# A change to a kernel

A Trainium2 kernel in Tile for eight cores. Each change is traced through the code before it is run; then its result is given, and at the end why.

## The inputs

From the reference program:

~~~python
D_MODEL = 1024
BATCH = 1
SEQ = 1024
DEPTH = 1
DEC_BATCH = 1
DEC_SEQ = 512
PAST_LEN = 128
ATTN_WIDTH = D_MODEL // 2
CONV_WIDTH = D_MODEL - ATTN_WIDTH
HEAD_DIM = 64
N_HEADS = ATTN_WIDTH // HEAD_DIM
N_KV_HEADS = 2
KV_GROUP = N_HEADS // N_KV_HEADS
KV_WIDTH = N_KV_HEADS * HEAD_DIM
IN_WIDTH = ATTN_WIDTH + 2 * KV_WIDTH + 2 * CONV_WIDTH
CONV_K = 31
GRID_W = 64
ROPE_THETA = 10000.0
AXIS_DIM = HEAD_DIM // 2
Q_BLOCK = 128
N_EXPERTS = 16
EXPERT_FF = 2 * D_MODEL
CAPACITY_FACTOR = 2
EPS = 1e-6
kernel_name = "hymba_attn_conformer_ec_moe_encoder"
_drawn_inputs = setup_float32
def setup_float32(seed: int = 0) -> dict:
    key = jax.random.key(0)
    ks = jax.random.split(key, 20)
    f32 = jnp.float32
    def nrm(k, shape, scale):
        return jax.random.normal(k, shape, f32) * scale
    def gain(k, shape):
        return 1.0 + 0.02 * jax.random.normal(k, shape, f32)
    return {
        "x_prompt": nrm(ks[0], (BATCH, SEQ, D_MODEL), 1.0),
        "x_sample": nrm(ks[1], (DEC_BATCH, DEC_SEQ, D_MODEL), 1.0),
        "attn_norm_g": gain(ks[2], (DEPTH, D_MODEL)),
        "w_in": nrm(ks[3], (DEPTH, D_MODEL, IN_WIDTH), D_MODEL ** -0.5),
        "q_norm_g": gain(ks[4], (DEPTH, HEAD_DIM)),
        "k_norm_g": gain(ks[5], (DEPTH, HEAD_DIM)),
        "conv_dw_w": nrm(ks[6], (DEPTH, CONV_K, CONV_WIDTH), CONV_K ** -0.5),
        "conv_dw_b": nrm(ks[7], (DEPTH, CONV_WIDTH), 0.02),
        "conv_ln_g": gain(ks[8], (DEPTH, CONV_WIDTH)),
        "conv_ln_b": nrm(ks[9], (DEPTH, CONV_WIDTH), 0.02),
        "attn_out_g": gain(ks[10], (DEPTH, ATTN_WIDTH)),
        "conv_out_g": gain(ks[11], (DEPTH, CONV_WIDTH)),
        "w_out": nrm(ks[12], (DEPTH, D_MODEL, D_MODEL), D_MODEL ** -0.5),
        "ffn_norm_g": gain(ks[13], (DEPTH, D_MODEL)),
        "w_router": nrm(ks[14], (DEPTH, D_MODEL, N_EXPERTS), D_MODEL ** -0.5),
        "w_gate": nrm(ks[15], (DEPTH, N_EXPERTS, D_MODEL, EXPERT_FF), D_MODEL ** -0.5),
        "w_up": nrm(ks[16], (DEPTH, N_EXPERTS, D_MODEL, EXPERT_FF), D_MODEL ** -0.5),
        "w_down": nrm(ks[17], (DEPTH, N_EXPERTS, EXPERT_FF, D_MODEL), EXPERT_FF ** -0.5),
    }
def setup_float32(seed=0):
    import zlib
    import numpy as np
    out = dict(_drawn_inputs(seed))
    spreads = {}
    factors = {'q_norm_g': 4.269,
     'k_norm_g': 3.853,
     'conv_ln_g': 4.043,
     'conv_ln_b': 4.695,
     'attn_out_g': 4.389,
     'conv_out_g': 4.23,
     'ffn_norm_g': 4.272}
    for name, (base, spread) in spreads.items():
        noise = np.random.default_rng([zlib.crc32(name.encode()), seed]).standard_normal(out[name].shape)
        drawn = base * np.exp(spread * noise) if base else spread * noise
        out[name] = __import__('jax').numpy.asarray(drawn.astype(out[name].dtype))
    for name, factor in factors.items():
        out[name] = (out[name] * factor).astype(out[name].dtype)
    return out
def setup_inputs():
    return {k: jnp.asarray(v).astype(jnp.bfloat16) for k, v in setup_float32(0).items()}
~~~

## The kernel

This version passes the check below. Parts that the changes do not touch are left out, as marked.

~~~python
import contextlib
import numpy as np
import concourse.bass as bass
import concourse.tile as tile
from concourse import mybir
F32 = mybir.dt.float32
BF = mybir.dt.bfloat16
FP = mybir.dt.float16
ACT = mybir.ActivationFunctionType
ALU = mybir.AluOpType
AX = mybir.AxisListType
ET = mybir.EngineType
GRP = [list(range(8))]
EPS = 1e-6
ALL8 = ("core_a", "core_b", "hbm")
KB = 1024
def input_shard_spec():
    return {
        "w_gate": (None, ALL8, None, None),
        "w_up": (None, ALL8, None, None),
        "w_down": (None, ALL8, None, None),
    }
def _rope_table():
    n = 1024
    row = np.repeat(np.arange(n // 64, dtype=np.float64), 64)
    col = np.tile(np.arange(64, dtype=np.float64), n // 64)
    inv = 10000.0 ** (-np.arange(0, 32, 2, dtype=np.float64) / 32)
    ang = np.concatenate([row[:, None] * inv, col[:, None] * inv], axis=-1)
    c, s = np.cos(ang), np.sin(ang)
    t = np.zeros((n, 128), np.float32)
# ... lines 31 to 35 left out
def _tables():
    p = np.arange(128)
    eye = np.eye(128, dtype=np.float32)
    iota = np.tile(p.astype(np.float32), (128, 1))
    i32 = (p[:, None] % 32 == np.arange(32)[None, :]).astype(np.float32)
    sel = np.zeros((128, 4, 8), np.float32)
    for j in range(4):
        for t in range(8):
            sel[4 * t + j, j, t] = 1.0
    c16 = np.concatenate([eye, iota, i32, sel.reshape(128, 32), p[:, None] + 128.0 * np.arange(8), np.tile(128.0 * (7 - np.arange(8)), (128, 1))], axis=1).astype(np.float16)
    tri = np.where(p[None, :] > p[:, None], 1e-37, 0.0).astype(np.float32)
    pair = (p[:, None] % 64 == p[None, :] % 64).astype(np.float32)
    c32 = np.concatenate([eye, tri, pair, np.ones((128, 128), np.float32)], axis=1)
    pc = np.zeros((8, 128, 8 + 256), np.float32)
    rope = _rope_table()
    for c in range(8):
# ... lines 52 to 64 left out
        pc[c, 64:128, 136:264] = rope[c * 64:(c + 1) * 64]
    return c16, c32, pc, np.arange(1024, dtype=np.float16)[None]
def kernel(tc, ins, outs):
    nc = tc.nc
# ... lines 69 to 76 left out
    with contextlib.ExitStack() as st:
        RG = st.enter_context(tc.tile_pool(name="RG", bufs=1))
        cst = st.enter_context(tc.tile_pool(name="cst", bufs=1))
        f2 = st.enter_context(tc.tile_pool(name="f2", bufs=8))
        sm = st.enter_context(tc.tile_pool(name="sm", bufs=4))
        ps = st.enter_context(tc.tile_pool(name="ps", bufs=8, space=bass.MemoryType.PSUM))
        dr = st.enter_context(tc.tile_pool(name="dr", bufs=1, space=bass.MemoryType.DRAM))
        st.enter_context(tc.manual_schedule(engines={ET.PE, ET.SP}))
        def R(shape, dt, name, kb):
            return RG.tile(shape, dt, name=name, offset=int(kb * KB))
        def T2(shape, dt, name):
            return f2.tile(shape, dt, name=name, tag="f2")
        def PS(shape, dt, name):
            return ps.tile(shape, dt, name=name, tag="b")
        def S(shape, name, dt=F32):
            n = int(np.prod(shape[1:])) * mybir.dt.size(dt)
            tag = 32 if n <= 32 else 64 if n <= 64 else 1024 if n > 512 else 512
            return sm.tile(shape, dt, name=name, tag=f"s{tag}", bufs=(24 if tag == 32 else 4))
        def rsq(out, ss, scale, eps, cols):
            t = S([128, cols], "rsq_t")
            p0 = out.start_partition()
            p = out.shape[0]
            tv = t[p0:p0 + p]
            pool.tensor_scalar(tv, ss, scale, eps, op0=ALU.mult, op1=ALU.add)
            pool.tensor_tensor(out, tv, nhalf[p0:p0 + p, 0:cols], op=ALU.pow)
# ... lines 102 to 106 left out
        c16 = cst.tile([128, 336], FP, name="c16")
        act.dma_start(out=c16[:], in_=c16_t[:, :])
        gx = cst.tile([128, 8], BF, name="gx")
        act.dma_start(out=gx[:], in_=ins["attn_norm_g"][0, :].rearrange("(k p) -> p k", p=128), allow_slow_non_contiguous=True)
        qkg = cst.tile([128, 2, 64], BF, name="qkg")
# ... lines 112 to 115 left out
        pcs = cst.tile([128, 264], F32, name="pcs")
# ... lines 117 to 127 left out
        c32 = cst.tile([128, 512], F32, name="c32")
# ... lines 129 to 137 left out
        dwb = cst.tile([128, 4], BF, name="dwb")
# ... lines 139 to 144 left out
        wr = cst.tile([128, 8, 16], BF, name="wr")
        sp.dma_start(out=wr[:], in_=ins["w_router"][0].rearrange("(k p) e -> p k e", p=128))
        wo = R([128, 8, 1024], BF, "wo", 124)
        def load_wo(k, n):
            sp.dma_start(out=wo[:, k:k + n], in_=ins["w_out"][0].rearrange("(k p) c -> p k c", p=128)[:, k:k + n])
        io = cst.tile([128, 1024], FP, name="io")
# ... lines 151 to 156 left out
        nhalf = cst.tile([128, 8], F32, name="nhalf")
        pool.memset(nhalf[:], -0.5)
        ones = cst.tile([128, 1], FP, name="ones")
        pool.memset(ones[:], 1.0)
        wch = {}
        ORDER = [(k, c) for c in range(4) for k in "gu"] + [("d", c) for c in range(4)]
        def load_chunk(e, i):
            kind, c = ORDER[i]
            t = R([128, 4096], BF, f"w{kind}{e}{c}", 8 * i)
            if kind == "d":
                v = t[:].rearrange("p (k c) -> p k c", k=16)
                src = ins["w_down"][0, e].rearrange("(k p) c -> p k c", p=128)[:, :, c * 256:(c + 1) * 256]
            else:
                v = t[:].rearrange("p (k c) -> p k c", k=8)
                w = ins["w_gate"] if kind == "g" else ins["w_up"]
                src = w[0, e].rearrange("(k p) c -> p k c", p=128)[:, :, c * 512:(c + 1) * 512]
            sp.dma_start(out=v, in_=src)
            wch[(e, kind, c)] = v
        identb = cst.tile([128, 128], BF, name="identb")
        dve.tensor_copy(identb[:], ident)
        gxf = cst.tile([128, 8], F32, name="gxf")
        dve.tensor_copy(gxf[:], gx[:])
        xT = R([128, 8, 2, 256], FP, "xT", 140)
        xn_ss = cst.tile([128, 4], F32, name="xn_ss")
        xn_rs = cst.tile([128, 4], F32, name="xn_rs")
        pts = [PS([128, 4, 256], BF, "pt") for _ in range(2)]
        def x_split(ti, xt):
            for k in range(8):
                pe.transpose(pts[k // 4][:, k % 4, ti * 128:(ti + 1) * 128], xt[:, k * 128:(k + 1) * 128], identb[:])
            for k in range(8):
                p = pts[k // 4][:, k % 4, ti * 128:(ti + 1) * 128]
                o = xT[:, k, :, ti * 128:(ti + 1) * 128]
                act.activation(o[:, 0, :], p, ACT.Copy, scale=gxf[:, k:k + 1])
                dve.scalar_tensor_tensor(o[:, 1, :], p, gxf[:, k:k + 1], o[:, 0, :], op0=ALU.mult, op1=ALU.subtract)
        ms = cst.tile([128, 4], F32, name="ms")
        eq = cst.tile([128, 2, 4], F32, name="eq")
        def x_norm(i, xt):
            junk = T2([128, 1024], BF, "junk")
            act.activation(junk[:], xt[:], ACT.Square, accum_out=xn_ss[:, i:i + 1])
            pool.tensor_scalar(ms[:, i:i + 1], xn_ss[:, i:i + 1], 1.0 / 1024, EPS, op0=ALU.mult, op1=ALU.add)
            pool.tensor_tensor(xn_rs[:, i:i + 1], ms[:, i:i + 1], nhalf[:, 0:1], op=ALU.pow)
            if i != 1:
                dve.tensor_scalar(eq[:, 0, i:i + 1], ms[:, i:i + 1], 64 * EPS, None, op0=ALU.mult)
                dve.tensor_scalar(eq[:, 1, i:i + 1], ms[:, i:i + 1], EPS, None, op0=ALU.mult)
        x_norm(0, x0)
        x_split(0, x0)
        rt = []
        for s in range(2):
            rp = ropes[s]
            t = cst.tile([128, 2, 2, 64], F32, name=f"rt{s}")
# ... lines 207 to 215 left out
        def rope(src, rows, nh, j, s, out, rs):
            T = rows.stop - rows.start
            raw = T2([128, nh * 64], F32, "raw")
            act.copy(raw[rows], src)
            r3 = raw[rows].rearrange("p (h d) -> p h d", d=64)
            t1 = T2([128, nh, 64], F32, "t1")
            dve.tensor_tensor(t1[rows], src.rearrange("p (h d) -> p h d", d=64),
                              rt[s][rows, j, 0, :].unsqueeze(1).to_broadcast([T, nh, 64]), op=ALU.mult)
            t2 = T2([128, nh, 64], F32, "t2")
            v2 = t2[rows].rearrange("p h (d two) -> p h d two", two=2)
            s2 = r3.rearrange("p h (d two) -> p h d two", two=2)
            b2 = rt[s][rows, j, 1, :].rearrange("p (d two) -> p d two", two=2)
            for o, eng in ((0, pool if nh > 2 else dve), (1, dve)):
                eng.tensor_tensor(v2[:, :, :, o], s2[:, :, :, 1 - o],
                                  b2[:, :, o].unsqueeze(1).to_broadcast([T, nh, 32]), op=ALU.mult)
            dve.tensor_tensor(t1[rows], t1[rows], t2[rows], op=ALU.add)
            dve.tensor_tensor(out, t1[rows], rs.unsqueeze(2).to_broadcast([T, nh, 64]), op=ALU.mult)
        KA, KB_, VA, qA, qB = [None] * 2, [None] * 2, [None] * 2, [None] * 2, [None] * 2
        AT = 76
        KA[0] = R([128, 2, 8, 128], FP, "KA0", AT)
# ... lines 236 to 242 left out
        qA[1] = cst.tile([128, 2, 4, 64], FP, name="qA1")
# ... lines 244 to 254 left out
        def k_side(s, src_k, src_v, vrows, T, rsi):
# ... lines 256 to 269 left out
            vs = cst.tile([128, 2, 129], FP, name=f"vs{s}")
# ... lines 271 to 274 left out
        def k_transpose(s, kh, kl, T):
            pka = PS([128, 2, T], FP, "pka")
            pkb = PS([64, 2, T], FP, "pkb")
            for h in range(2):
                pe.transpose(pka[:, h, :], kh[0:T, h, :, :].rearrange("p a d -> p (a d)"), ident[:T, :T])
            for h in range(2):
                pe.transpose(pkb[:, h, :], kl[0:T, h, :], ident[:T, :T])
            ka = R([128, 2, T], FP, f"ksa{s}", 152 + 0.5 * s)
            kb = R([64, 2, T], FP, f"ksb{s}", 153 + 0.5 * s)
            dve.tensor_copy(ka[:], pka[:])
            act.copy(kb[:], pkb[:])
            return ka, kb
        CW = ((0, 160, 128), (160, 96, 64))
        conv_pc = {}
        def conv_proj(s, c):
            lo, w, _ = CW[s]
            pc = PS([128, 2, 256], F32, "pc")
            for j, wt in enumerate((wcv, wcg)):
                n = 0
                for hl in range(2):
                    for k in range(8):
                        pe.matmul(pc[:, j, 0:w], lhsT=wt[:, k, c * 128:(c + 1) * 128], rhs=xT[:, k, hl, lo:lo + w],
                                  start=n == 0, stop=n == 15)
                        n += 1
            conv_pc[s, c] = pc
        Uhl = [R([128, 4, 2, 160], FP, "Uhl0", 148), R([128, 4, 2, 96], FP, "Uhl1", 150.5)]
        ud = [dr.tile([512, 320], FP, name="ud0"), dr.tile([512, 192], FP, name="ud1")]
        USH = [R([128, 16, 316], FP, "USH0", 52), R([128, 16, 188], FP, "USH1", 52 + 10112 / 1024)]
        def glu(s, c):
# ... lines 304 to 312 left out
            dve.scalar_tensor_tensor(u[:], th[:], 1.0, cr[:], op0=ALU.add, op1=ALU.mult)
            for o, i, n in (((16, 0, 144), (0, 144, 16)) if s == 0 else ((0, 0, 96),)):
                act.copy(Uhl[s][:, c, 0, o:o + n], u[:, i:i + n])
                (dve if s == 0 else pool).tensor_tensor(Uhl[s][:, c, 1, o:o + n], u[:, i:i + n], Uhl[s][:, c, 0, o:o + n], op=ALU.subtract)
            sp.dma_start(out=ud[s][c * 128:(c + 1) * 128], in_=Uhl[s][:, c].rearrange("p a t -> p (a t)"))
        def shift(s, c):
            n = 2 * CW[s][1] - 4
            src = ud[s][c * 128:(c + 1) * 128].rearrange("(g c) x -> c g x", c=32)
            for j in range(4):
                sp.dma_start(out=USH[s][32 * j:32 * j + 32, 4 * c:4 * c + 4, :], in_=src[:, :, j + 1:j + 1 + n])
        khP, klP, vsP = k_side(0, pkP[:, 0:128], pkP[:, 128:256], slice(0, 128), 128, 0)
        pqP = PS([128, 512], F32, "pq")
# ... lines 325 to 331 left out
        Rb = cst.tile([128, 256], F32, name="Rb")
# ... lines 333 to 335 left out
        for ti in range(2):
            D = S([128, 128], "D")
            dve.tensor_scalar(D[:], identf, xn_rs[:, 0:1] if ti == 0 else rsm[:], None, op0=ALU.mult)
            pe.matmul(pR[:, ti * 128:(ti + 1) * 128], lhsT=onesf, rhs=D[:], start=True, stop=True)
        dve.tensor_copy(Rb[:], pR[:])
        kaP, kbP = k_transpose(0, khP, klP, 128)
        with tc.collective(replica_groups=GRP, shared_outs=[KA[0][:], KB_[0][0:64], VA[0][:]], sems=2, stream="kp") as cc:
            r1, r2 = cc.sems
            i1 = cc.remote_dma_broadcast_einops(KA[0][:], kaP[:], remote_sem=r1, repeat="R p h t -> S p h R t")
            i2 = cc.remote_dma_broadcast_einops(KB_[0][0:64], kbP[:], remote_sem=r1, repeat="R p h t -> S p h R t")
            i3 = cc.remote_dma_broadcast_einops(VA[0][:].rearrange("p r h d -> p r (h d)"), vsP[:].rearrange("p h d -> p (h d)"),
                                                remote_sem=r2, repeat="R p f -> S p R f")
            cc.wait_inc(r1, i1 + i2, acquire=[KA[0][:], KB_[0][0:64]])
            cc.wait_inc(r2, i3, acquire=[VA[0][:]])
        def q_side(s, src, nh, rsi):
            sq = T2([128, nh * 64], F32, "sq")
            act.activation(sq[:], src, ACT.Square)
            ss = S([128, 8], "qss")
            dve.tensor_reduce(ss[:, 0:nh], sq[:].rearrange("p (h d) -> p h d", d=64), axis=AX.X, op=ALU.add)
            rs = S([128, 8], "qrs")
            rsq(rs[:, 0:nh], ss[:, 0:nh], 1.0, eq[:, 0, rsi:rsi + 1], nh)
            qf = T2([128, nh, 64], F32, "qf")
            rope(src, slice(0, 128), nh, 0, s, qf[:], rs[:, 0:nh])
            qh = T2([128, nh, 2, 64], FP, "qh")
            if s == 0:
                parts = ((slice(0, 128), slice(0, 4), 0), (slice(0, 128), slice(4, 8), 1))
            else:
                parts = ((slice(0, 64), slice(0, 4), 0), (slice(64, 128), slice(0, 4), 1))
            for rows, hs, hi in parts:
# ... lines 365 to 385 left out
        dwp = cst.tile([128, 16, 8], F32, name="dwp")
# ... lines 387 to 390 left out
        mx = cst.tile([128, 2, 8], F32, name="mx")
        dwbf = cst.tile([128, 4], F32, name="dwbf")
        dve.tensor_copy(dwbf[:], dwb[:])
        CV = [R([128, 4, 128], F32, "CV0", 120), R([128, 4, 64], F32, "CV1", 122)]
        def pass1(i):
            for b in range(2):
                for g in range(2):
                    h = g * 4 + i
                    pm = PS([128, 512], F32, "pm")
                    rows = slice(64 * g, 64 * g + 64)
                    pe.matmul(pm[:], lhsT=qA[0][rows, h, :], rhs=Kf[0][rows, g, b * 512:(b + 1) * 512], start=True, stop=True)
                    dve.reduce_max(mx[:, b, h:h + 1], pm[:], axis=AX.X)
# ... lines 403 to 430 left out
        for tg in range(8):
            (dve if tg == 5 else pool).tensor_tensor(Wd[:, tg], dwp[:, :, tg].unsqueeze(2).to_broadcast([128, 16, 32]),
                               i32.unsqueeze(1).to_broadcast([128, 16, 32]), op=ALU.mult)
        pass1(1)
        Vd = dr.tile([512, 258], FP, name="Vd")
        def kq_s():
            kaS, kbS = k_transpose(1, khS, klS, 64)
            with tc.collective(replica_groups=GRP, shared_outs=[KA[1][:], KB_[1][0:64], Vd[:]], sems=2, stream="ks") as cc:
                r1, r2 = cc.sems
                i1 = cc.remote_dma_broadcast_einops(KA[1][:], kaS[:], remote_sem=r1, repeat="R p h t -> S p h R t")
                i2 = cc.remote_dma_broadcast_einops(KB_[1][0:64], kbS[:], remote_sem=r1, repeat="R p h t -> S p h R t")
                i3 = cc.remote_dma_broadcast_einops(Vd[:], vsS[64:128].rearrange("p h d -> p (h d)"),
                                                    remote_sem=r2, repeat="R p f -> S (R p) f")
                cc.wait_inc(r1, i1 + i2, acquire=[KA[1][:], KB_[1][0:64]])
                cc.wait_inc(r2, i3, acquire=[Vd[:]])
        def q_s():
            pqb = PS([128, 4, 2, 64], FP, "pqb")
            for h in range(4):
                pe.transpose(pqb[:, h].rearrange("p g t -> p (g t)"), qhS[:, h].rearrange("p a d -> p (a d)"), ident)
            dve.tensor_copy(qA[1][:], pqb[:].rearrange("p i g t -> p g i t"))
            act.copy(qB[1][0:64, 0], pqb[0:64, :, 0, :])
            act.copy(qB[1][0:64, 1], pqb[64:128, :, 1, :])
# ... lines 453 to 495 left out
        PT = [R([128, 8, 512], FP, f"PT{g}", 100 + 8 * g) for g in range(2)]
# ... lines 497 to 499 left out
        def max_rows(g):
            pn = PS([128, 128], FP, "pn")
            pe.transpose(pn[64:68, :], nm[:, g * 4:(g + 1) * 4], ident, tile_position=(0, 64))
            dve.tensor_tensor(qB[0][64:68, g * 4:(g + 1) * 4, :], pn[64:68, :].unsqueeze(1).to_broadcast([4, 4, 128]),
                              pcs[64:68, 1:5].unsqueeze(2).to_broadcast([4, 4, 128]), op=ALU.mult)
        def scores(g, r):
            p = PS([128, 512], F32, "pst")
            pe.matmul(p[:], lhsT=Kf[0][:, g, r * 128:(r + 1) * 128],
                      rhs=qA[0][:, g * 4:(g + 1) * 4, :].rearrange("p h t -> p (h t)"), start=True, stop=False)
            pe.matmul(p[:], lhsT=Lf[0][0:68, g, r * 128:(r + 1) * 128],
                      rhs=qB[0][0:68, g * 4:(g + 1) * 4, :].rearrange("p h t -> p (h t)"), start=False, stop=True)
            act.activation(PT[g][:, r, :], p[:], ACT.Exp)
        pov = [None, None]
        def pv(g, r):
            if r == 0:
                pov[g] = PS([128, 4, 65], F32, "pov")
            for h in range(4):
                for hl in range(2):
                    w = 65 if hl == 0 else 64
                    pe.matmul(pov[g][:, h, 0:w], lhsT=PT[g][:, r, h * 128:(h + 1) * 128],
                              rhs=VA[0][:, r, g, 65 * hl:65 * hl + w],
                              start=(r == 0 and h == 0 and hl == 0), stop=(r == 7 and h == 3 and hl == 1), skip_group_check=True)
        at = [T2([128, 512], F32, "at") for _ in range(2)]
        def att_out(g):
            rc = S([128, 4], "rc")
            dve.reciprocal(rc[:], pov[g][:, :, 64])
            dve.tensor_tensor(at[0][:, g * 256:(g + 1) * 256].rearrange("p (h d) -> p h d", d=64),
                              pov[g][:, :, 0:64], rc[:].unsqueeze(2).to_broadcast([128, 4, 64]), op=ALU.mult)
        mxs = cst.tile([128, 2, 2], FP, name="mxs")
        def pass1_s():
            for ip in range(2):
                for g in range(2):
                    pm = PS([128, 512], F32, "pm")
                    rows = slice(64 * g, 64 * g + 64)
                    pe.matmul(pm[:], lhsT=qA[1][rows, g, 2 * ip:2 * ip + 2, :].rearrange("p i t -> p (i t)"),
                              rhs=Kf[1][rows, g, :], start=True, stop=True)
                    dve.reduce_max(mxs[:, g, ip:ip + 1], pm[:], axis=AX.X)
        def max_rows_s(g):
            pn = PS([128, 128], FP, "pn")
            pe.transpose(pn[64:66, :], mxs[:, g, :], ident, tile_position=(0, 64))
            dve.tensor_tensor(qB[1][64:66, g].rearrange("p (a b) t -> p a (b t)", a=2), pn[64:66, :].unsqueeze(1).to_broadcast([2, 2, 128]),
                              pcs[64:66, 5:7].unsqueeze(2).to_broadcast([2, 2, 128]), op=ALU.mult)
        def scores_s(g, r):
            p = PS([128, 256], F32, "pst")
            pe.matmul(p[:], lhsT=Kf[1][:, g, r * 128:(r + 1) * 128], rhs=qA[1][:, g].rearrange("p i t -> p (i t)"),
                      start=True, stop=False)
            pe.matmul(p[:], lhsT=Lf[1][0:66, g, r * 128:(r + 1) * 128], rhs=qB[1][0:66, g].rearrange("p i t -> p (i t)"),
                      start=False, stop=True)
            act.activation(PTs[:, r, g, :], p[:], ACT.Exp)
        povs = [None, None]
        def pv_s(g):
            povs[g] = PS([128, 2, 65], F32, "pov")
            n = 0
            for r in range(4):
                for ip in range(2):
                    for hl in range(2):
                        w = 65 if hl == 0 else 64
                        pe.matmul(povs[g][:, ip, 0:w], lhsT=PTs[:, r, g, ip * 128:(ip + 1) * 128],
                                  rhs=VA[1][:, r, g, 65 * hl:65 * hl + w], start=n == 0, stop=n == 15, skip_group_check=True)
# ... lines 559 to 565 left out
        def conv_post(s):
            T = 128 if s == 0 else 64
# ... lines 568 to 575 left out
            rsq(rl[:T], mv[:T, 1:2], 1.0, EPS, 1)
            yield
            z = T2([128, 512], F32, "z")
            dve.scalar_tensor_tensor(z[:T], pcv[:T], mv[:T, 0:1], gb[:T, 2, :], op0=ALU.subtract, op1=ALU.mult)
            dve.scalar_tensor_tensor(z[:T], z[:T], rl[:T], gb[:T, 3, :], op0=ALU.mult, op1=ALU.add)
            tz = T2([128, 512], F32, "tz")
            act.activation(tz[:T], z[:T], ACT.Tanh, scale=0.5)
            yield
            dve.scalar_tensor_tensor(z[:T], tz[:T], 1.0, z[:T], op0=ALU.add, op1=ALU.mult)
            cz[s] = z
            yield
        cz, hlv = {}, {}
        def split_norm(s, v, gi, eps):
            T = 128 if s == 0 else 64
# ... lines 590 to 593 left out
            rsq(rs[:T], ss[:T], 1.0 / 512, eps, 1)
            yield
            dve.scalar_tensor_tensor(v[:T], v[:T], rs[:T], gb[:T, gi, :], op0=ALU.mult, op1=ALU.mult)
            o = T2([128, 2, 512], FP, "hl")
            act.copy(o[:T, 0], v[:T])
            dve.tensor_tensor(o[:T, 1], v[:T], o[:T, 0], op=ALU.subtract)
            hlv[s, gi] = o
            yield
        mT = [R([128, 16, 128], FP, "mT0", 96), R([128, 16, 64], FP, "mT1", 152)]
        def mix_T(s, o, j):
            T = 128 if s == 0 else 64
            pa = PS([128, 8, T], FP, "pa")
            for hl in range(2):
                for k in range(4):
                    pe.transpose(pa[:, hl * 4 + k, :], o[:T, hl, k * 128:(k + 1) * 128], ident[:T, :T])
            (act.copy if j == 0 or s == 1 else dve.tensor_copy)(mT[s][:, 8 * j:8 * j + 8, :], pa[:])
        rowd = [dr.tile([3, 8, 128], F32, name="rd0"), dr.tile([3, 8, 64], F32, name="rd1")]
        hd = [dr.tile([1024, 1024], FP, name="hd0"), dr.tile([512, 1024], FP, name="hd1")]
        def step(g, n=1):
            for _ in range(n):
                next(g, None)
        def drain(g):
            for _ in g:
                pass
        rl, rsc = {}, {}
        SQ = ((1024, 128, 8), (512, 64, 4))
        def rank_load(e, s):
            n, cap, nt = SQ[s]
            col = S([128, 8], "col")
            flat = rowd[s][e].rearrange("r t -> (r t)")
            sp.dma_start(out=col[:, 0:nt], in_=flat.rearrange("(j p) -> p j", p=128), allow_slow_non_contiguous=True)
            row = R([128, n], F32, f"row{e}{s}", 100 + 4 * e if s == 0 else 116 + 2 * e)
            sp.dma_start(out=row[:], in_=flat.partition_broadcast(128))
            if e == 0:
                rsc[s] = S([128, 8], "rsc")
                sp.dma_start(out=rsc[s][:, 0:nt], in_=rowd[s][2].rearrange("r t -> (r t)").rearrange("(j p) -> p j", p=128),
                             allow_slow_non_contiguous=True)
            return row, col
        def router(s):
            T = 128 if s == 0 else 64
            x1 = X1[s]
            W = 1024 if s == 0 else 512
            pf = T2([128, 512], F32, "pf")
            hh = [T2([128, 2, 512], FP, "hh") for _ in range(W // 512)]
            ss = S([128, 2], "ss2")
            hT = [T2([128, 8, T], FP, "hT") for _ in range(2)]
            nb = W // 512
            pfs = [pf] + [T2([128, 512], F32, "pf") for _ in range(nb - 1)]
            share = tc.collective(replica_groups=GRP, shared_outs=[hd[s][:]], sems=1, stream=f"h{s}")
            cc = share.__enter__()
            inc = 0
            for b in range(nb):
                if s == 0:
                    dve.tensor_tensor(pfs[b][:], x1[:, b * 512:(b + 1) * 512], gff[:, b * 512:(b + 1) * 512], op=ALU.mult)
                else:
                    for v in range(2):
                        rows = slice(64 * v, 64 * v + 64)
                        dve.tensor_tensor(pfs[b][rows], x1[rows], gff[rows, v * 512:(v + 1) * 512], op=ALU.mult)
                act.copy(hh[b][:, 0], pfs[b][:])
            for b in range(nb):
                dve.tensor_tensor(hh[b][:, 1], pfs[b][:], hh[b][:, 0], op=ALU.subtract)
                for v in ((b,) if s == 0 else (0, 1)):
                    src = hh[b][:, 0, :] if s == 0 else hh[0][64 * v:64 * v + 64, 0, :]
                    inc += cc.remote_dma_broadcast_einops(hd[s][:, v * 512:(v + 1) * 512], src, remote_sem=cc.sems[0],
                                                          repeat="R p f -> S (R p) f")
            cc.wait_inc(cc.sems[0], inc, acquire=[hd[s][:]])
            share.__exit__(None, None, None)
            for hl in range(2):
                ph = PS([128, 8, T], FP, "ph")
                if s == 0:
                    for k in range(8):
                        pe.transpose(ph[:, k, :], hh[k // 4][:, hl, (k % 4) * 128:(k % 4 + 1) * 128], ident)
                    (act.copy if hl == 0 else dve.tensor_copy)(hT[hl][:], ph[:])
                else:
                    for k in range(4):
                        pe.transpose(ph[:, 2 * k:2 * k + 2, :].rearrange("p a t -> p (a t)"), hh[0][:, hl, k * 128:(k + 1) * 128], ident)
                    (act.copy if hl == 0 else dve.tensor_copy)(
                        hT[hl][:].rearrange("p (a k) t -> p a k t", a=2), ph[:].rearrange("p (k a) t -> p a k t", a=2))
            junk = T2([128, 1024], BF, "junk")
            act.activation(junk[:, 0:W], x1[:], ACT.Square, accum_out=ss[:, 0:1])
            if s == 1:
                pp = PS([128, 1], F32, "pp")
                pe.matmul(pp[:], lhsT=pair, rhs=ss[:, 0:1], start=True, stop=True)
                dve.tensor_copy(ss[:, 1:2], pp[:])
            rs = S([128, 1], "rs")
            rsq(rs[:], ss[:, (0 if s == 0 else 1):(1 if s == 0 else 2)], 1.0 / 1024, EPS, 1)
            yield
            pl = PS([128, 16], F32, "pl")
            n = 0
            for hl in range(2):
                for k in range(8):
                    pe.matmul(pl[:T], lhsT=hT[hl][:, k, :], rhs=wr[:, k, :], start=n == 0, stop=n == 15)
                    n += 1
            lm = S([128, 1], "lm")
            dve.reduce_max(lm[:T], pl[:T], axis=AX.X)
            nb_ = S([128, 1], "nb")
            dve.scalar_tensor_tensor(nb_[:T], lm[:T], -1.0, rs[:T], op0=ALU.mult, op1=ALU.mult)
            ex = S([128, 16], "ex")
            se = S([128, 1], "se")
            act.activation(ex[:T], pl[:T], ACT.Exp, bias=nb_[:T], scale=rs[:T], accum_out=se[:T])
            dve.reciprocal(se[:T], se[:T])
            af = S([128, 24], "af")
            a3 = af[:T].rearrange("p (s a) -> p s a", a=3)
            dve.tensor_scalar(a3[:, :, 0:2], ex[:T].rearrange("p (s a) -> p s a", a=2), se[:T], None, op0=ALU.mult)
            pool.tensor_copy(a3[:, :, 2:3], rs[:T].unsqueeze(1).to_broadcast([T, 8, 1]))
            yield
            paf = PS([24, T], F32, "paf")
            pe.transpose(paf[:], af[:T], identf[:T, :T])
            aT = S([24, 128], "aT")
            dve.tensor_copy(aT[:, 0:T], paf[:])
            with tc.collective(replica_groups=GRP, shared_outs=[rowd[s][:]], sems=1, stream=f"aff{s}") as cc:
                (r,) = cc.sems
                inc = cc.remote_dma_broadcast_einops(rowd[s][:], aT[:, 0:T], remote_sem=r, rearrange="R (S a) t -> S a R t")
                cc.wait_inc(r, inc, acquire=[rowd[s][:]])
            yield
            for e in range(2):
                rl[e, s] = rank_load(e, s)
                yield
        L = cst.tile([128, 6], F32, name="L")
        LA = cst.tile([128, 8, 6], F32, name="LA")
        xg = [[R([128, 8, 128], FP, "xgP0", 96), R([128, 8, 64], FP, "xgS0", 146)],
              [R([128, 8, 128], FP, "xgP1", 98), R([128, 8, 64], FP, "xgS1", 147)]]
        ac = [R([128, 16, 128], BF, "acP", 140), R([128, 16, 64], BF, "acS", 144)]
        xrs = {}
        mk = dr.tile([64, 8], FP, name="mk")
        def rank(e, s, rc):
            n, cap, nt = SQ[s]
            row, col = rc
            tg = S([128, 8, 3], "tg", FP)
            dve.tensor_copy(tg[:, 0:nt, 0], tokid[:, 0:nt])
            prk = PS([128, 8], F32, "prk")
            wins = S([128, 8], "wins")
            for i in range(nt):
                C = T2([128, n], FP, "C")
                dve.scalar_tensor_tensor(C[:, i * 128:(i + 1) * 128], row[:, i * 128:(i + 1) * 128], col[:, i:i + 1], tri,
                                         op0=ALU.subtract, op1=ALU.is_lt)
                if i < nt - 1:
                    dve.tensor_scalar(C[:, (i + 1) * 128:n], row[:, (i + 1) * 128:n], col[:, i:i + 1], None, op0=ALU.is_le)
                    junk = T2([128, n], FP, "junk")
                    act.activation(junk[:, (i + 1) * 128:n], C[:, (i + 1) * 128:n], ACT.Copy, accum_out=wins[:, i:i + 1])
                for j in range(i, nt):
                    pe.matmul(prk[:, j:j + 1], lhsT=C[:, j * 128:(j + 1) * 128], rhs=ones[:],
                              start=(i == 0 and j == 0), stop=(i == nt - 1 and j == nt - 1), skip_group_check=True)
                yield
            rk = S([128, 8], "rk")
            dve.tensor_tensor(rk[:, 0:nt - 1], later[:, 8 - nt:7], wins[:, 0:nt - 1], op=ALU.subtract)
            dve.tensor_tensor(rk[:, 0:nt - 1], rk[:, 0:nt - 1], prk[:, 0:nt - 1], op=ALU.add)
            dve.tensor_copy(rk[:, nt - 1:nt], prk[:, nt - 1:nt])
            dve.tensor_copy(tg[:, 0:nt, 1], col[:, 0:nt])
            dve.tensor_copy(tg[:, 0:nt, 2], rsc[s][:, 0:nt])
            OH = T2([128, nt, cap], FP, "OH")
            for j in range(nt):
                dve.tensor_scalar(OH[:, j, :], iota[:, 0:cap], rk[:, j:j + 1], None, op0=ALU.is_equal)
            yield
            pi = PS([128, 2, 3], F32, "pi")
            for j in range(nt):
                pe.matmul(pi[0:cap, 0, :], lhsT=OH[:, j, :], rhs=tg[:, j, :], start=j == 0, stop=j == nt - 1)
            ix = S([128, 1], "ix", mybir.dt.uint32)
            dve.tensor_copy(ix[0:cap], pi[0:cap, 0, 0:1])
            rsl = S([128, 1], "rsl")
            dve.tensor_copy(rsl[0:cap], pi[0:cap, 0, 2:3])
            dg = S([128, 128], "dg", FP)
            dve.tensor_scalar(dg[0:cap, 0:cap], ident[0:cap, 0:cap], rsl[0:cap], None, op0=ALU.mult)
            if s == 0:
                dve.tensor_copy(L[:, 2 * e:2 * e + 2], pi[:, 0, 0:2])
            else:
                rows = slice(64 * e, 64 * e + 64)
                for j in range(nt):
                    pe.matmul(pi[rows, 1, :], lhsT=OH[:, j, :], rhs=tg[:, j, :], start=j == 0, stop=j == nt - 1,
                              skip_group_check=True)
                dve.tensor_copy(L[rows, 4:6], pi[rows, 1, 0:2])
            xr = T2([128, 1024], FP, "xr")
            pool.indirect_dma_start(out=xr[0:cap, :], out_offset=None, in_=hd[s][:],
                                    in_offset=bass.IndirectOffsetOnAxis(ap=ix[0:cap, 0:1], axis=0))
            xrs[e, s] = xr
            yield
            for b in range(2):
                px = PS([128, 4, cap], F32, "px")
                for k in range(4):
                    pe.matmul(px[:, k, :], lhsT=xr[0:cap, (4 * b + k) * 128:(4 * b + k + 1) * 128], rhs=dg[0:cap, 0:cap],
                              start=True, stop=True)
                (act.copy if b == 0 else dve.tensor_copy)(xg[e][s][:, 4 * b:4 * b + 4], px[:])
            yield
        def gate_up(e, s, hook=lambda m: None):
            cap = SQ[s][1]
            per = 256 // cap
            for m0 in range(0, 16, per):
                pab = PS([128, 2, per, cap], F32, "pab")
                for i in range(per):
                    m = m0 + i
                    for j, kd in enumerate("gu"):
                        w = wch[(e, kd, m // 4)]
                        for k in range(8):
                            pe.matmul(pab[:, j, i, :], lhsT=w[:, k, (m % 4) * 128:(m % 4 + 1) * 128], rhs=xg[e][s][:, k, :],
                                      start=(j == 0 and i == 0 and k == 0), stop=(j == 1 and i == per - 1 and k == 7),
                                      skip_group_check=True)
                    hook(m)
                sl = S([128, per, cap], "sl")
                act.activation(sl[:], pab[:, 0], ACT.Silu)
                dve.tensor_tensor(ac[s][:, m0:m0 + per, :], sl[:], pab[:, 1], op=ALU.mult)
        Rp = [R([128, 2, 8, 64], BF, f"Rp{e}", 148 + 2 * e) for e in range(2)]
        Rs = R([128, 2, 8, 64], BF, "Rs", 158)
        def down_p(e, hook=lambda m: None):
            Op = T2([128, 2, 8, 64], BF, "Op")
            for a in range(2):
                py = PS([128, 512], F32, "py")
                for q in range(2):
                    for k in range(16):
                        pe.matmul(py[:, q * 256:(q + 1) * 256], lhsT=ac[0][:, k, :], rhs=wch[(e, "d", 2 * a + q)][:, k, :],
                                  start=(q == 0 and k == 0), stop=(q == 1 and k == 15), skip_group_check=True)
                    hook(2 * a + q)
                f = py[:].rearrange("p (s f) -> p s f", s=8)
                act.copy(Op[:, a, 0:4], f[:, 0:4])
                dve.tensor_copy(Op[:, a, 4:8], f[:, 4:8])
                with tc.collective(replica_groups=GRP, shared_outs=[Rp[e][:, a]], sems=1, stream="down") as cc:
                    (r,) = cc.sems
                    i1 = cc.remote_dma_broadcast_einops(Rp[e][:, a], Op[:, a], remote_sem=r, rearrange="R p S f -> S p R f")
                    cc.wait_inc(r, i1, acquire=[Rp[e][:, a]])
                yield
        def down_s(e, hook=lambda a: None):
            rs_ = Rs[64 * e:64 * e + 64]
            for a in range(2):
                Os = T2([64, 8, 64], BF, "Os")
                py = PS([128, 256], F32, "pys")
                for k in range(16):
                    for v in range(2):
                        pe.matmul(py[64 * v:64 * v + 64, :], lhsT=ac[1][:, k, :], rhs=wch[(e, "d", 2 * a + v)][:, k, :],
                                  start=k == 0, stop=k == 15)
                hook(a)
                act.copy(Os[:, 0:4], py[0:64, :].rearrange("p (s f) -> p s f", s=4))
                dve.tensor_copy(Os[:, 4:8], py[64:128, :].rearrange("p (s f) -> p s f", s=4))
                with tc.collective(replica_groups=GRP, shared_outs=[rs_[:, a]], sems=1, stream="down") as cc:
                    (r,) = cc.sems
                    inc = cc.remote_dma_broadcast_einops(rs_[:, a], Os[:], remote_sem=r, rearrange="R p S f -> S p R f")
                    cc.wait_inc(r, inc, acquire=[rs_[:, a]])
        X1 = [R([128, 1024], F32, "X1p", 112), R([128, 512], F32, "X1s", 152)]
        pmP, pmS = [None, None], []
        def out_mm_p(hh, kk, wk, first, last):
            if first:
                pmP[hh] = PS([128, 512], F32, "pmP")
            for hl in range(2):
                for k in range(4):
                    pe.matmul(pmP[hh][:], lhsT=mT[0][:, kk + hl * 4 + k, :], rhs=wo[:, wk + k, hh * 512:(hh + 1) * 512],
                              start=(first and hl == 0 and k == 0), stop=(last and hl == 1 and k == 3))
        def out_mm_s(kk, wk, first, last):
            if first:
                pmS.append(PS([128, 512], F32, "pmS"))
            for hl in range(2):
                for k in range(4):
                    for v in range(2):
                        pe.matmul(pmS[0][64 * v:64 * v + 64, :], lhsT=mT[1][:, kk + hl * 4 + k, :],
                                  rhs=wo[:, wk + k, v * 512:(v + 1) * 512], start=(first and hl == 0 and k == 0),
                                  stop=(last and hl == 1 and k == 3))
        conv(0, 3)
        max_rows(0)
        pass1_s()
        for r in range(3):
            scores(0, r)
        conv(1, 0)
        conv(1, 1)
        max_rows_s(0)
# ... lines 855 to 862 left out
        cp1 = conv_post(1)
        step(cp1)
        for r in range(3, 6):
            scores(0, r)
        step(cp1)
        pv_s(0)
        pv_s(1)
        sao1 = split_norm(1, at[1], 0, EPS)
        step(sao1)
        cp0 = conv_post(0)
        step(cp0)
        step(cp1)
        sco1 = split_norm(1, cz[1], 1, 4 * EPS)
        step(sco1)
        for r in range(6, 8):
            scores(0, r)
        step(sao1)
        step(cp0)
        for i in range(7, 9):
            load_chunk(0, i)
        for r in range(4):
            pv(0, r)
        mix_T(1, hlv[1, 0], 0)
        step(sco1)
        for r in range(2):
            scores(1, r)
        out_mm_s(0, 0, True, False)
        step(cp0)
        mix_T(1, hlv[1, 1], 1)
        for r in range(2, 4):
# ... lines 893 to 901 left out
        sco0 = split_norm(0, cz[0], 1, 4 * EPS)
        step(sco0)
        for r in range(4):
            pv(1, r)
        next(r1)
        for r in range(6, 8):
            scores(1, r)
        step(sco0)
        next(r1)
        for r in range(4, 8):
            pv(1, r)
        att_out(1)
        sao0 = split_norm(0, at[0], 0, EPS)
        step(sao0)
        mix_T(0, hlv[0, 1], 1)
        next(r1)
        st.enter_context(tc.manual_schedule(engines={ET.Pool}))
        step(sao0)
        out_mm_p(0, 8, 4, True, False)
        next(r1)
        mix_T(0, hlv[0, 0], 0)
        out_mm_p(1, 8, 4, True, False)
        load_chunk(0, 9)
        add = lambda hh: dve.tensor_tensor(X1[0][:, hh * 512:(hh + 1) * 512], pmP[hh][:], xrP[:, hh * 512:(hh + 1) * 512], op=ALU.add)
        out_mm_p(0, 0, 0, False, True)
        out_mm_p(1, 0, 0, False, True)
        with tc.manual_schedule(engines={ET.DVE}):
            add(0)
            rank01 = rank(0, 1, rl[0, 1])
            step(rank01, 4)
            add(1)
            r0 = router(0)
            next(r0)
            next(r0)
            step(rank01)
            next(r0)
            step(rank01)
        next(r0)
        load_chunk(0, 10)
        load_chunk(0, 11)
        drain(r0)
        drain(r1)
        step(rank01)
        rank00 = rank(0, 0, rl[0, 0])
        r10 = rank(1, 0, rl[1, 0])
        r11 = rank(1, 1, rl[1, 1])
        def bg0(m):
            if 4 <= m < 13 or m == 15:
                step(rank00)
        gate_up(0, 1, bg0)
        down_s(0, lambda a: step(r10, 2))
        drain(rank00)
        XDp = R([128, 8, 2, 64], F32, "XDp", 154)
        xd1 = dr.tile([512, 2, 64], F32, name="xd1")
        with tc.collective(replica_groups=GRP, shared_outs=[XDp[:], xd1[:]], sems=1, stream="res") as cc:
            (r,) = cc.sems
            inc = 0
            for a in range(2):
                inc += cc.remote_dma_broadcast_einops(XDp[:, :, a, :], X1[0][:, a * 512:(a + 1) * 512].rearrange("p (s f) -> p s f", s=8),
                                                      remote_sem=r, rearrange="R p S f -> S p R f")
                inc += cc.remote_dma_broadcast_einops(xd1[:, a, :], X1[1][64 * a:64 * a + 64].rearrange("p (s f) -> p s f", s=8),
                                                      remote_sem=r, rearrange="R p S f -> S (R p) f")
            cc.wait_inc(r, inc, acquire=[XDp[:], xd1[:]])
        def bg(m):
            if m < 6:
                step(r10)
            elif m < 12:
                step(r11)
        with tc.manual_schedule(engines={ET.DVE}):
            gate_up(0, 0, bg)
        for i in range(8):
            load_chunk(1, i)
        with tc.collective(replica_groups=GRP, shared_outs=[LA[:]], sems=1, stream="lists") as cc:
            (r,) = cc.sems
            inc = cc.remote_dma_broadcast_einops(LA[:], L[:], remote_sem=r, repeat="R p f -> S p R f")
            cc.wait_inc(r, inc, acquire=[LA[:]])
        drain(down_p(0))
        drain(r10)
        drain(r11)
        for i in range(8, 12):
            load_chunk(1, i)
        Gp = [R([128, 8, 1024], FP, "Gp0", 100), R([128, 8, 1024], FP, "Gp1", 124)]
        Gs = R([128, 8, 512], FP, "Gs", 116)
        accP = [PS([128, 4, 2, 64], F32, f"acc{i}") for i in range(2)]
        accS = PS([128, 4, 2, 64], F32, "accS")
        def gmat(G, n, c, r):
            dve.tensor_scalar(G[:, r, :], io[:, 0:n], LA[:, r, c:c + 1], LA[:, r, c + 1:c + 2], op0=ALU.is_equal, op1=ALU.mult)
        def combine_p(e, halves):
            for b in range(2):
                for t in range(4):
                    lo = (b * 4 + t) * 128
                    for r in range(8):
                        pe.matmul(accP[b][:, t, halves], lhsT=Gp[e][:, r, lo:lo + 128], rhs=Rp[e][:, halves, r, :],
                                  start=(e == 0 and t == 0 and r == 0), stop=(e == 1 and t == 3 and r == 7), skip_group_check=True)
        def combine_s(a):
            for t in range(4):
                for r in range(8):
                    pe.matmul(accS[:, t, a], lhsT=Gs[:, r, t * 128:(t + 1) * 128], rhs=Rs[:, a, r, :],
                              start=(a == 0 and t == 0 and r == 0), stop=(a == 1 and t == 3 and r == 7), skip_group_check=True)
        ya = [R([128, 8, 8, 64], BF, "ya0", 100), R([128, 8, 8, 64], BF, "ya1", 108)]
        yas = [R([128, 4, 8, 64], BF, "yas0", 0), R([128, 4, 8, 64], BF, "yas1", 4)]
        def out_p(a):
            yb = T2([128, 8, 64], BF, "yb")
            for b in range(2):
                dve.tensor_tensor(yb[:, 4 * b:4 * b + 4], accP[b][:, :, a, :], XDp[:, 4 * b:4 * b + 4, a, :], op=ALU.add)
            with tc.collective(replica_groups=GRP, shared_outs=[ya[a][:]], sems=1, stream=f"out{a}") as cc:
                (r,) = cc.sems
                inc = cc.remote_dma_broadcast_einops(ya[a][:], yb[:], remote_sem=r, repeat="R p t f -> S p t R f")
                cc.wait_inc(r, inc, acquire=[ya[a][:]])
            sp.dma_start(out=outs[0][0].rearrange("(t p) c -> p t c", p=128)[:, :, a * 512:(a + 1) * 512],
                         in_=ya[a][:].rearrange("p t r f -> p t (r f)"))
        def out_s(a):
            ys = T2([128, 4, 64], BF, "ys")
            dve.tensor_tensor(ys[:], accS[:, :, a, :], xds[:, :, a, :], op=ALU.add)
            with tc.collective(replica_groups=GRP, shared_outs=[yas[a][:]], sems=1, stream=f"outs{a}") as cc:
                (r,) = cc.sems
                inc = cc.remote_dma_broadcast_einops(yas[a][:], ys[:], remote_sem=r, repeat="R p t f -> S p t R f")
                cc.wait_inc(r, inc, acquire=[yas[a][:]])
            sp.dma_start(out=outs[1][0].rearrange("(t p) c -> p t c", p=128)[:, :, a * 512:(a + 1) * 512],
                         in_=yas[a][:].rearrange("p t r f -> p t (r f)"))
        xds = T2([128, 4, 2, 64], F32, "xds")
        sp.dma_start(out=xds[:], in_=xd1[:].rearrange("(t p) v f -> p t v f", p=128))
        def gm(m):
            if m < 8:
                gmat(Gp[0], 1024, 0, m)
            else:
                gmat(Gp[1], 1024, 2, m - 8)
                gmat(Gs, 512, 4, m - 8)
# ... lines 1030 to 1034 left out
        def half_b(m):
            if m == 7:
                combine_p(1, slice(1, 2))
                out_p(1)
        gate_up(1, 1, half_b)
        down_s(1)
        for a in range(2):
            combine_s(a)
            out_s(a)
~~~

## The check

Each version is built for the chip and then run in the instruction-level simulator with its race detector on. The run must end, and the outputs must be finite and agree with the reference within bounds. A version can fail by a data race, a semaphore race, a deadlock, NaN or inf, wrong values, a read of memory that it has not written, or a refusal by the build. The simulator fills memory that was never written with NaN and refuses most reads of bytes that still belong to an earlier tile. Tile gives a tile its slot at its first write; tiles of one tag take their slots in the order in which the code first writes them, while other ready work may be reordered; a deadlock over slots is found when the kernel is built.

## Change 1, to the kernel above

~~~diff
--- before.py
+++ after.py
@@ -639,9 +639,12 @@
             hT = [T2([128, 8, T], FP, "hT") for _ in range(2)]
             nb = W // 512
             pfs = [pf] + [T2([128, 512], F32, "pf") for _ in range(nb - 1)]
-            share = tc.collective(replica_groups=GRP, shared_outs=[hd[s][:]], sems=1, stream=f"h{s}")
-            cc = share.__enter__()
-            inc = 0
+            def share(v):
+                src = hh[v][:, 0, :] if s == 0 else hh[0][64 * v:64 * v + 64, 0, :]
+                dst = hd[s][:, v * 512:(v + 1) * 512]
+                with tc.collective(replica_groups=GRP, shared_outs=[dst], sems=1, stream=f"h{s}{v}") as cc:
+                    inc = cc.remote_dma_broadcast_einops(dst, src, remote_sem=cc.sems[0], repeat="R p f -> S (R p) f")
+                    cc.wait_inc(cc.sems[0], inc, acquire=[dst])
             for b in range(nb):
                 if s == 0:
                     dve.tensor_tensor(pfs[b][:], x1[:, b * 512:(b + 1) * 512], gff[:, b * 512:(b + 1) * 512], op=ALU.mult)
@@ -652,12 +655,10 @@
                 act.copy(hh[b][:, 0], pfs[b][:])
             for b in range(nb):
                 dve.tensor_tensor(hh[b][:, 1], pfs[b][:], hh[b][:, 0], op=ALU.subtract)
-                for v in ((b,) if s == 0 else (0, 1)):
-                    src = hh[b][:, 0, :] if s == 0 else hh[0][64 * v:64 * v + 64, 0, :]
-                    inc += cc.remote_dma_broadcast_einops(hd[s][:, v * 512:(v + 1) * 512], src, remote_sem=cc.sems[0],
-                                                          repeat="R p f -> S (R p) f")
-            cc.wait_inc(cc.sems[0], inc, acquire=[hd[s][:]])
-            share.__exit__(None, None, None)
+            for v in range(1 if s == 0 else 2):
+                share(v)
+            if s == 0:
+                yield
             for hl in range(2):
                 ph = PS([128, 8, T], FP, "ph")
                 if s == 0:
@@ -705,6 +706,8 @@
                 (r,) = cc.sems
                 inc = cc.remote_dma_broadcast_einops(rowd[s][:], aT[:, 0:T], remote_sem=r, rearrange="R (S a) t -> S a R t")
                 cc.wait_inc(r, inc, acquire=[rowd[s][:]])
+            if s == 0:
+                share(1)
             yield
             for e in range(2):
                 rl[e, s] = rank_load(e, s)
@@ -810,7 +813,7 @@
                     i1 = cc.remote_dma_broadcast_einops(Rp[e][:, a], Op[:, a], remote_sem=r, rearrange="R p S f -> S p R f")
                     cc.wait_inc(r, i1, acquire=[Rp[e][:, a]])
                 yield
-        def down_s(e, hook=lambda a: None):
+        def down_s(e, hook=lambda a, k: None):
             rs_ = Rs[64 * e:64 * e + 64]
             for a in range(2):
                 Os = T2([64, 8, 64], BF, "Os")
@@ -819,7 +822,7 @@
                     for v in range(2):
                         pe.matmul(py[64 * v:64 * v + 64, :], lhsT=ac[1][:, k, :], rhs=wch[(e, "d", 2 * a + v)][:, k, :],
                                   start=k == 0, stop=k == 15)
-                hook(a)
+                    hook(a, k)
                 act.copy(Os[:, 0:4], py[0:64, :].rearrange("p (s f) -> p s f", s=4))
                 dve.tensor_copy(Os[:, 4:8], py[64:128, :].rearrange("p (s f) -> p s f", s=4))
                 with tc.collective(replica_groups=GRP, shared_outs=[rs_[:, a]], sems=1, stream="down") as cc:
@@ -932,10 +935,11 @@
             add(1)
             r0 = router(0)
             next(r0)
+            step(rank01)
             next(r0)
             step(rank01)
             next(r0)
-            step(rank01)
+            next(r0)
         next(r0)
         load_chunk(0, 10)
         load_chunk(0, 11)
@@ -946,10 +950,15 @@
         r10 = rank(1, 0, rl[1, 0])
         r11 = rank(1, 1, rl[1, 1])
         def bg0(m):
-            if 4 <= m < 13 or m == 15:
+            if m >= 10:
                 step(rank00)
+        def bd0(a, k):
+            if a == 0 and k in (2, 4, 7, 12):
+                step(rank00)
+            elif a == 1 and k in (5, 12):
+                step(r10)
         gate_up(0, 1, bg0)
-        down_s(0, lambda a: step(r10, 2))
+        down_s(0, bd0)
         drain(rank00)
         XDp = R([128, 8, 2, 64], F32, "XDp", 154)
         xd1 = dr.tile([512, 2, 64], F32, name="xd1")
~~~

### Trace

**Step 1. The diff, hunk by hunk.**
- Router, first hunk: the single collective on `hd[s][:]` becomes a closure `share(v)`. It opens its own collective on one column half of `hd[s]`, with one semaphore and stream `h{s}{v}`.
- Router, second hunk: s=1 calls `share(0)` and `share(1)` at once. s=0 calls only `share(0)` and then gains a `yield`.
- Router, third hunk: s=0 calls `share(1)` after the `aff` collective, so `hh[1]` (tag f2) lives longer.
- `down_s`: the hook becomes `hook(a, k)`, called once for each k inside the accumulation into `py`.
- Driver around `rank01` and `r0`: one `step(rank01)` moves ahead of the second `next(r0)`, another moves ahead of the third, and one more `next(r0)` is added.
- `bg0` and `bd0`: the step schedule of `rank00` and `r10` is redistributed. Tiles touched include C, junk, OH and xr (f2), prk and pi (PSUM), and `L`.

**Step 2. Does `share(v)` send the right bytes?** For s=0, v=0 the source is `hh[0][:, 0, :]`, [128, 512], into `hd[0][:, 0:512]`. For v=1 it is `hh[1][:, 0, :]` into columns 512:1024. For s=1 the sources are `hh[0][0:64]` and `hh[0][64:128]`. These are the pairs the old loop formed. `act.copy(hh[b][:, 0], pfs[b][:])` writes both sources before either send. Each half has its own semaphore, and its wait takes exactly its own `inc`.

**Step 3. Can the gather of `hd[0]` be reached before `share(1)`?** The gather reads `hd[s][:]`, both halves, so it depends on both acquires. For s=0 it sits in `rank00`, which is created after `drain(r0)`, hence after `share(1)` in code order. For s=1 both shares come in the first part of `router(1)`, and `rank01` starts later. This closes on `rank00 = rank(0, 0, rl[0, 0])` following `drain(r0)`.

**Step 4. Generator counts for `r0`.** The yields for s=0 are now: share(0), rs, af, aff with share(1), load e=0, load e=1. Inside the DVE block there are four `next(r0)`, reaching aff with share(1). The one outside reaches `rank_load(0, 0)`. Formerly three plus one reached the same place. `drain(r0)` performs the last load.

**Step 5. `rank01` counts.** With nt=4 the yields are four C trips, OH (5), gather (6) and px (7). `step(rank01, 4)` finishes the trips, the two inner steps do OH and the gather, and the outer step does px. The count is unchanged; only the interleaving with `r0` moves.

**Step 6. Do the eight f2 slots suffice with the new order?** The first writes from `router(0)` on are pfs0, hh0, pfs1, hh1, OH, hT0, hT1, junk, xr. pfs0 and pfs1 are finished by the `hh[b][:, 1]` subtractions, before OH is written. hh0 ends after the transposes and `share(0)`. OH ends with the `pi` matmuls, which precede the gather. At xr the live ones are hh1, hT0, hT1, xr and possibly junk, at most five of eight from this list. No cycle appears: `share(1)` needs no slot of f2, only `hh[1]` and its peers.

**Step 7. `down_s` hook and PSUM.** `hook(a, k)` runs after both v matmuls of trip k, so PE interleaves `prk` and `pi` matmuls with an open group in `py`. The Trainium skill says a `first_mm` clears bits over its own bank; `py`, `prk` and `pi` are separate PSUM tiles in separate banks, so the open sums survive. `down_s(1)` uses the default `lambda a, k: None`, which accepts two arguments.

**Step 8. `rank00` counts.** For nt=8 the yields are eight C trips, OH (9), gather with the `L[:, 0:2]` write (10), px (11). `bg0` steps at m = 10 to 15, which is 6. `bd0` at a=0 steps at k = 2, 4, 7, 12, which is 4 more, 10 in all. The old count was m = 4 to 12 (9) plus m = 15, also 10. `drain(rank00)` does px before `gate_up(0, 0)` reads `xg[0][0]`. This is sound.

**Step 9. `r10` counts: is `L[:, 2:4]` written before it is sent?** The writer is `dve.tensor_copy(L[:, 2 * e:2 * e + 2], pi[:, 0, 0:2])` with e=1, s=0. It lies after the OH yield, so it runs in the tenth step of `r10`.
- Before: `lambda a: step(r10, 2)` ran for a = 0 and 1, giving 4 steps. `bg` stepped at m = 0 to 5, giving 6. The total of 10 just reached the `L` write.
- After: `bd0` steps `r10` only at a=1, k = 5 and 12, giving 2. `bg` is unchanged with 6. The total is 8, which ends after trip i=7, before even OH.

`drain(rank00)` does not advance `r10`. Between the end of `gate_up(0, 0, bg)` and the lists collective stand only `load_chunk(1, i)` calls.

**Step 10. What the lists collective then reads.** `cc.remote_dma_broadcast_einops(LA[:], L[:], remote_sem=r, repeat="R p f -> S p R f")` reads all six columns of `L`. `drain(r10)` comes after it and after `drain(down_p(0))`. In traced order the write of columns 2:4 is therefore later than the read, and dependency tracking makes the write wait for the read, not the reverse. `L = cst.tile([128, 6], F32, name="L")` has no printed fill, and the only printed writers are those in `rank`. Columns 0:2 come from `rank00` step 10, rows 0:64 of columns 4:6 from `rank01`, and rows 64:128 from `r11` step 6, reached at m = 11. Columns 2:4 alone have no writer before the send.

**Step 11. Downstream.** The bytes are NaN fill. `gmat(Gp[1], 1024, 2, m - 8)` would use `LA[:, r, 2:3]` and `LA[:, r, 3:4]` as scalars; the multiply by NaN fills `Gp[1]`, and `combine_p(1, ...)` carries it into the prompt output. Nothing later sends the lists again.

**Step 12. Remaining place.** `xg[1][0]` is written by `drain(r10)`, which precedes every expert-1 product in the printed code. That part stays ordered.

**Step 13. Weighing.** The router split, slots and banks close. The shortened `r10` schedule is certain on every schedule: the lists broadcast reads two columns of `L` that have never been written. The forecast is a failure by a read of unwritten memory at that broadcast; NaN on the way is the other face of the same fault.

Verdict before the run: it reads memory that it has not written, or goes out of bounds (chance of passing: 3 in 100).

### Result

The version read memory that it had not written, or went out of bounds.

~~~text
concourse.bass_interp.WorkerFailure: Worker process crashed during simulation: 1 (exit code 1), 2 (exit code 1), 3 (exit code 1), 4 (exit code 1), 5 (exit code 1), 6 (exit code 1), 7 (exit code 1), 8 (exit code 1)
Worker 1 raised RuntimeError: Attempt to read data for sbuf tensor L_1304 (id: 161) accessed memory that's partially uninitialized
(The other workers' errors are in this exception's `raised`, and on stderr.)
~~~

## Trying a fix

Step 9 of the trace found this fault: `L_1304` is the cst tile `L`, and the uninitialized part is columns 2:4, because `r10` gets 2 + 6 steps where its `L` write needs ten. The repair supplies the two missing steps inside `bd0`, keeping both hook positions and `bg` as they are.

~~~diff
--- before.py
+++ after.py
@@ -957,5 +957,5 @@
                 step(rank00)
             elif a == 1 and k in (5, 12):
-                step(r10)
+                step(r10, 2)
         gate_up(0, 1, bg0)
         down_s(0, bd0)
~~~

Two doubled steps give four, and `bg` adds six, so `r10` reaches its tenth step and writes `L[:, 2:4]` at m = 5, before the lists broadcast. `r11` still reaches its sixth at m = 11. The extra C and junk tiles fall inside the second `py` group, one pair more per hook; each is released by work placed before anything that waits. A hidden fault in the split share of `hd`, which the crash may have preceded, is the main remaining risk. Chance of passing: 87 in 100.

The patched version passed the check.

The pass confirms that ten steps of `r10` before the lists send are enough, and that the split shares and finer hooks pass in this combination; no run tested those hunks alone, and the patched version was not run on a chip. The patch cures the fault and gives up only single-stepping of `r10` at its two hooks. By count, `bg` could mend it too, though this was not run: `r10` while m < 8, then `r11` while m < 14.

## Why change 1 failed

The deciding rule is that dependencies follow traced order, so a write traced after the read waits for it and cannot feed it. It comes from Tile's tracking of accesses, which has no knowledge of which value was meant. Before the change only the step count of the hooks protected the send, with none to spare, since `drain(r10)` is traced later.

A chip would be harmed (not run): `gmat(Gp[1], 1024, 2, m - 8)` would use leftover bytes as token indices and weights, and no later send corrects `LA`.

The trace in hindsight. Step 9 decided it, and step 10 then tied the missing columns to the lists send. Steps 8, 9 and 10 hold when their counts are recounted from the code.

The failing run settles the choice left in step 13: the simulator refused the read of `L` itself, before any NaN travelled on. The patched version's pass shows that the split shares, the slots and the finer `down_s` hook of steps 2 to 8 meet the check together with the mended count. Step 10 took it that no left-out line fills `L`; the message bears that out.

To carry over. When a change redistributes the steps of a generator over hooks, recount the steps taken before each consumer that is not behind a drain, and compare that with the step in which the generator writes what the consumer reads.
